# A change to a kernel

A Trainium2 kernel in Tile for eight cores. Each change is traced through the code before it is run; then its result is given, and at the end why.

## The inputs

From the reference program:

~~~python
D_MODEL = 1024
BATCH = 1
SEQ = 1024
DEPTH = 1
GRID_W = 64
CTX_LEN = 256
D_POOL = 1024
POOL_GROUPS = 4
POOL_WINDOWS = (2, 4, 8, 16)
POOL_GW = D_POOL // POOL_GROUPS
D_LRU = 1024
LRU_BLOCKS = 8
LRU_BW = D_LRU // LRU_BLOCKS
LRU_CONV_W = 4
LRU_C = 8.0
D_FF = 3 * D_MODEL
FFN_CONV_W = 3
N_MOD = 6
EPS = 1e-6
D_IN = D_POOL + 2 * D_LRU + 2 * D_MODEL
SPLITS = (D_POOL, D_POOL + D_LRU, D_POOL + 2 * D_LRU, D_POOL + 2 * D_LRU + D_MODEL)
kernel_name = 'hybrid_pool_rglru_convffn_dit_block'
_drawn_inputs = setup_float32
def setup_float32(seed: int = 0) -> dict:
    key = jax.random.key(0)
    ks = jax.random.split(key, 32)
    f32 = jnp.float32
    def nrm(k, shape, scale):
        return jax.random.normal(k, shape, f32) * scale
    p_lam = jax.random.uniform(ks[19], (DEPTH, 2, D_LRU), f32, 0.9, 0.999)
    return {
        'x': nrm(ks[0], (BATCH, SEQ, D_MODEL), 1.0),
        'c': nrm(ks[1], (BATCH, D_MODEL), 1.0),
        'ctx': nrm(ks[2], (BATCH, CTX_LEN, D_MODEL), 1.0),
        'c_ctx': nrm(ks[3], (D_MODEL,), 1.0),
        'w_mod': nrm(ks[4], (DEPTH, D_MODEL, N_MOD * D_MODEL), D_MODEL ** -0.5),
        'b_mod': nrm(ks[5], (DEPTH, N_MOD * D_MODEL), 0.01),
        'g_pre_mix': 1.0 + nrm(ks[6], (DEPTH, D_MODEL), 0.05),
        'g_post_mix': 1.0 + nrm(ks[7], (DEPTH, D_MODEL), 0.05),
        'g_pre_ffn': 1.0 + nrm(ks[8], (DEPTH, D_MODEL), 0.05),
        'g_post_ffn': 1.0 + nrm(ks[9], (DEPTH, D_MODEL), 0.05),
        'w_in': nrm(ks[10], (DEPTH, D_MODEL, D_IN), D_MODEL ** -0.5),
        'pool_w': nrm(ks[11], (DEPTH, POOL_GROUPS, POOL_GW, POOL_GW), POOL_GW ** -0.5),
        'pool_scale': 1.0 + nrm(ks[12], (DEPTH, D_POOL), 0.1),
        'lru_conv_w': nrm(ks[13], (DEPTH, LRU_CONV_W, D_LRU), LRU_CONV_W ** -0.5),
        'lru_conv_b': nrm(ks[14], (DEPTH, D_LRU), 0.01),
        'lru_wa': nrm(ks[15], (DEPTH, 2, LRU_BLOCKS, LRU_BW, LRU_BW), LRU_BW ** -0.5),
        'lru_ba': nrm(ks[16], (DEPTH, 2, D_LRU), 0.01),
        'lru_wx': nrm(ks[17], (DEPTH, 2, LRU_BLOCKS, LRU_BW, LRU_BW), LRU_BW ** -0.5),
        'lru_bx': nrm(ks[18], (DEPTH, 2, D_LRU), 0.01),
        'lru_lambda': jnp.log(p_lam) - jnp.log1p(-p_lam),
        'w_proj_pool': nrm(ks[20], (DEPTH, D_POOL, D_MODEL), D_POOL ** -0.5),
        'w_proj_lru': nrm(ks[21], (DEPTH, D_LRU, D_MODEL), D_LRU ** -0.5),
        'w_out': nrm(ks[22], (DEPTH, D_MODEL, D_MODEL), D_MODEL ** -0.5),
        'w_up': nrm(ks[23], (DEPTH, D_MODEL, 2 * D_FF), D_MODEL ** -0.5),
        'ffn_conv_w': nrm(ks[24], (DEPTH, FFN_CONV_W, FFN_CONV_W, 1, D_FF), 1.0 / FFN_CONV_W),
        'ffn_conv_b': nrm(ks[25], (DEPTH, D_FF), 0.01),
        'w_down': nrm(ks[26], (DEPTH, D_FF, D_MODEL), D_FF ** -0.5),
    }
def setup_float32(seed=0):
    import zlib
    import numpy as np
    out = dict(_drawn_inputs(seed))
    spreads = {}
    factors = {'ctx': 22.851,
     'b_mod': 3.164,
     'lru_conv_b': 6.088,
     'lru_ba': 64.0,
     'lru_bx': 39.628,
     'ffn_conv_b': 8.0}
    for name, (base, spread) in spreads.items():
        noise = np.random.default_rng([zlib.crc32(name.encode()), seed]).standard_normal(out[name].shape)
        drawn = base * np.exp(spread * noise) if base else spread * noise
        out[name] = __import__('jax').numpy.asarray(drawn.astype(out[name].dtype))
    for name, factor in factors.items():
        out[name] = (out[name] * factor).astype(out[name].dtype)
    return out
def setup_inputs():
    return {k: jnp.asarray(v).astype(jnp.bfloat16) for k, v in setup_float32(0).items()}
~~~

## The kernel

This version passes the check below. Parts that the changes do not touch are left out, as marked.

~~~python
import numpy as np
import ml_dtypes
import concourse.bass as bass
from concourse import mybir
from concourse.replica_groups import logical_to_physical_core_id, get_dma_mask_from_physical, CoreAddress
BF = mybir.dt.bfloat16
F32 = mybir.dt.float32
AF = mybir.ActivationFunctionType
OP = mybir.AluOpType
ET = mybir.EngineType
GROUPS = [list(range(8))]
ALL = ("core_a", "core_b", "hbm")
def input_shard_spec():
    return {
        "x": (None, ALL, None),
        "ctx": (None, ALL, None),
        "lru_conv_w": (None, None, ALL),
        "lru_conv_b": (None, ALL),
        "lru_wa": (None, None, ALL, None, None),
        "lru_wx": (None, None, ALL, None, None),
        "lru_ba": (None, None, ALL),
        "lru_bx": (None, None, ALL),
# ... lines 23 to 26 left out
def pool_factors():
    facs = []
    for w in (2, 4, 8, 16):
        def one(n):
            pos = np.arange(n)
            lo = np.clip(pos - w // 2, 0, n)
            hi = np.clip(pos + w - w // 2, 0, n)
            j = np.arange(n)
            m = ((j[None] >= lo[:, None]) & (j[None] < hi[:, None])).astype(np.float64)
            return m / (hi - lo)[:, None]
        r, c = one(16), one(64)
        p = np.arange(128)
        rr = np.stack([r[:, 2 * t + p // 64].T for t in range(8)], axis=1)
        cc = c[:, p % 64].T
        facs.append(np.concatenate([rr.reshape(128, 128), cc], axis=1))
    return np.stack(facs).astype(np.float32)
class Arena:
    def __init__(self, pool):
        self.pool, self.taken = pool, []
    def __call__(self, name, shape, dtype, first, last):
        size = int(np.prod(shape[1:])) * (4 if dtype == F32 else 2)
        size = (size + 31) // 32 * 32
        at = 0
        live = sorted((o, o + s) for o, s, f, l in self.taken if not (l < first or f > last))
        for lo, hi in live:
            if at + size <= lo:
                break
            at = max(at, hi)
        self.taken.append((at, size, first, last))
        return self.pool.tile(shape, dtype, name=name, offset=at)
    def top(self):
        return max(o + s for o, s, _, _ in self.taken)
def kernel(tc, ins, outs):
# ... lines 60 to 64 left out
    with tc.sbuf_pool(name="small", bufs=1) as sm, tc.sbuf_pool(name="arena", bufs=1) as big, \
            tc.psum_pool(name="psum", bufs=1) as pp, \
            tc.manual_schedule():
        A = Arena(big)
        uid = [0]
        def P(bank, dtype=F32, banks=1):
            uid[0] += 1
            n = banks * (512 if dtype == F32 else 1024)
            return pp.tile([128, n], dtype, name=f"ps{uid[0]}", offset=bank * 2048)
        def small(name, shape, dtype=F32):
            return sm.tile(shape, dtype, name=name)
        def after(inst, on):
            tc.add_manual_dep(inst.ins, on.ins.name, mybir.DependencyInfo(mybir.DependencyClass.Sync, mybir.DependencyReason.DATA),
                              reason="keep the DMA queues free for the exchange")
            return inst
        zeros = small("zeros", [128, 512], BF)
        nc.vector.memset(zeros[:], 0.0)
        ccol = small("ccol", [128, 16], BF)
        xown = small("xown", [128, 1024], BF)
        cown = small("cown", [32, 1024], BF)
        ident2 = small("ident2", [128, 2, 128], BF)
        ident, nident = ident2[:, 0, :], ident2[:, 1, :]
        nc.gpsimd.dma_start(out=xown[:], in_=ins["x"][0])
        nc.sync.dma_start(out=cown[:], in_=ins["ctx"][0])
        with nc.allow_non_contiguous_dma("two vectors of 1024 as columns"):
            nc.sync.dma_start(out=ccol[:, 0:8], in_=ins["c"][0].rearrange("(k p) -> p k", p=128))
            nc.sync.dma_start(out=ccol[:, 8:16], in_=ins["c_ctx"][:].rearrange("(k p) -> p k", p=128))
        nc.sync.dma_start(out=ident2[:], in_=ident_d[:, :, :].rearrange("a p c -> p a c"))
        pid = nc.sync.partition_id()
        wmod1 = A("wmod1", [128, 8, 256], BF, 0, 0)
        w_mod_v = ins["w_mod"][0].rearrange("(k p) c -> p k c", p=128)
        nc.sync.dma_start(out=wmod1[:], in_=w_mod_v[:, :, bass.ds(pid * 256, 256)])
        st_a = small("st_a", [21, 128], BF)
        st_b = small("st_b", [66, 128], BF)
        rows = {}
        nrow = {0: 0, 1: 0}
        def vrow(eng, which, key, ap, n):
            at = nrow[which]
            rows[key] = (which, at)
            eng.dma_start(out=(st_a, st_b)[which][at:at + n, :], in_=ap)
            nrow[which] += n
        vrow(nc.sync, 0, "b_mod1", ins["b_mod"][0, bass.ds(pid * 256, 256)].rearrange("(k p) -> k p", p=128), 2)
        vrow(nc.gpsimd, 0, "g_pre_mix", ins["g_pre_mix"][0].rearrange("(k p) -> k p", p=128), 8)
        vrow(nc.gpsimd, 0, "lam", ins["lru_lambda"][0], 2)
        vrow(nc.gpsimd, 0, "conv_w", ins["lru_conv_w"][0], 4)
        vrow(nc.gpsimd, 0, "conv_b", ins["lru_conv_b"][:, :], 1)
        vrow(nc.gpsimd, 0, "ba", ins["lru_ba"][0], 2)
        vrow(nc.gpsimd, 0, "bx", ins["lru_bx"][0], 2)
        win = [A(f"win{b}", [128, 8, 128], BF, 0, 2) for b in range(3)]
        wing = A("wing", [128, 8, 256], BF, 0, 2)
        w_in_v = ins["w_in"][0].rearrange("(k p) c -> p k c", p=128)
        def load_win(b):
            return nc.sync.dma_start(out=win[b][:], in_=w_in_v[:, :, bass.ds(pid * 128 + b * 1024, 128)])
        fac = small("fac", [128, 192])
        nc.sync.dma_start(out=fac[:], in_=fac_d[bass.ds(pid // 2, 1), :, :].rearrange("g p f -> (g p) f"))
        load_win(1)
        wa = small("wa", [128, 2, 128], BF)
        wx = small("wx", [128, 2, 128], BF)
        nc.sync.dma_start(out=wa[:], in_=ins["lru_wa"][0].rearrange("s o c d -> c (s o) d"))
        nc.sync.dma_start(out=wx[:], in_=ins["lru_wx"][0].rearrange("s o c d -> c (s o) d"))
        eps = small("eps", [128, 1])
        nc.vector.memset(eps[:], 1e-6)
        dummy = small("dummy", [128, 1])
        nc.scalar.activation(dummy[:], eps[:], AF.Tanh)
        def warm(n, bank):
            p = P(bank)
            for _ in range(n):
                nc.tensor.matmul(p[:], lhsT=zeros[:, 0:128], rhs=zeros[:], start=True, stop=True)
        warm(11, 7)
        vca = small("vca", [128, 21])
        vcb = small("vcb", [128, 66])
        def col(key, i=0, n=1):
            which, o = rows[key]
            return (vca, vcb)[which][:, o + i:o + i + n]
        ssq = small("ssq", [128, 2])
        junk = small("junk", [128, 1024], BF)
        junka = small("junka", [128, 1024], BF)
        rstd = small("rstd", [128, 2])
        sendh = [A(f"sendh{i}", [128, 2, 160], BF, 0, 2) for i in range(4)]
        nc.scalar.activation(junka[0:32, :], cown[:], AF.Square, accum_out=ssq[0:32, 1:2])
        cth = small("cth", [128, 16])
        nc.scalar.activation(cth[:], ccol[:], AF.Tanh, scale=0.5)
        csil = small("csil", [128, 16])
        csb = small("csb", [128, 2, 8], BF)
        nc.vector.scalar_tensor_tensor(csil[:], cth[:], 1.0, ccol[:], OP.add, OP.mult)
        nc.vector.tensor_scalar(csb[:].rearrange("p a k -> p (a k)"), csil[:], 0.5, None, OP.mult)
        nc.scalar.activation(dummy[:], eps[:], AF.Sqrt)
        nc.vector.scalar_tensor_tensor(junk[:], xown[:], 1.0, xown[:], OP.mult, OP.mult, accum_out=ssq[:, 0:1])
        nc.scalar.activation(rstd[:, 0:1], ssq[:, 0:1], AF.Sqrt, scale=1.0 / 1024, bias=eps[:])
        nc.scalar.activation(rstd[0:32, 1:2], ssq[0:32, 1:2], AF.Sqrt, scale=1.0 / 1024, bias=eps[0:32, :])
        dgx = small("dgx", [128, 128], BF)
        dgc = small("dgc", [32, 32], BF)
        nc.vector.reciprocal(rstd[:, 0:1], rstd[:, 0:1])
        nc.vector.tensor_scalar(dgx[:], ident, rstd[:, 0:1], None, OP.mult)
        nc.vector.reciprocal(rstd[0:32, 1:2], rstd[0:32, 1:2])
        nc.vector.tensor_scalar(dgc[:], ident2[0:32, 0, 0:32], rstd[0:32, 1:2], None, OP.mult)
        ptv = [P(3 + i)[:, 0:320].rearrange("p (k t) -> p k t", k=2) for i in range(4)]
        for k in range(8):
            nc.tensor.matmul(ptv[k // 2][:, k % 2, 0:128], lhsT=xown[:, k * 128:(k + 1) * 128], rhs=dgx[:], start=True, stop=True)
        for k in range(8):
            nc.tensor.matmul(ptv[k // 2][:, k % 2, 128:160], lhsT=cown[:, k * 128:(k + 1) * 128], rhs=dgc[:], start=True, stop=True)
        pva = P(1, BF)
        nc.tensor.transpose(pva[:, 0:21], st_a[:], ident[0:21, 0:21])
        pm = P(2)
        for b in range(2):
            for k in range(8):
                nc.tensor.matmul(pm[:, 2 * b:2 * b + 2], lhsT=wmod1[:, k, b * 128:(b + 1) * 128], rhs=csb[:, :, k],
                                 start=k == 0, stop=k == 7)
        warm(13, 7)
        nc.vector.tensor_copy(sendh[0][:], ptv[0])
        nc.scalar.copy(sendh[1][:], ptv[1])
        nc.vector.tensor_copy(vca[:], pva[:, 0:21])
        modl1 = small("modl1", [128, 2, 2])
        nc.vector.tensor_tensor(modl1[:], pm[:, 0:4].rearrange("p (b j) -> p b j", j=2),
                                col("b_mod1", 0, 2).unsqueeze(2).to_broadcast([128, 2, 2]), OP.add)
        nc.vector.tensor_copy(sendh[2][:], ptv[2])
        nc.scalar.copy(sendh[3][:], ptv[3])
        nssq = small("nssq", [128, 1])
        ssqe = small("ssqe", [128, 1])
        nc.vector.tensor_scalar(nssq[:], ssq[:, 0:1], -1.0, None, OP.mult)
        nc.vector.scalar_tensor_tensor(ssqe[:], ssq[:, 0:1], 1.0 / 1024, eps[:], OP.mult, OP.add)
        moda1 = small("moda1", [128, 8, 4])
        hK = ((0, 2), (2, 2), (4, 2), (6, 2))
        hA = [A(f"hA{i}", [128, 8, n, 160], BF, 0, 2) for i, (_, n) in enumerate(hK)]
        def hk(k):
            return hA[k // 2][:, :, k % 2, :]
        upc = A("upc", [128, 259], BF, 1, 2)
        upx = A("upx", [128, 1027], BF, 1, 2)
        pmat = A("pmat", [128, 8, 16, 64], BF, 0, 1)
        def make_pmat(eng, t):
            eng.tensor_tensor(pmat[:, t], fac[:, 128:192].unsqueeze(1).to_broadcast([128, 16, 64]),
                              fac[:, t * 16:(t + 1) * 16].unsqueeze(2).to_broadcast([128, 16, 64]), OP.mult)
        with tc.collective(replica_groups=GROUPS, shared_outs=[moda1[:]] + [h[:] for h in hA], sems=5) as cc:
            inc_m = cc.remote_dma_broadcast_einops(moda1[:], modl1[:].rearrange("p b j -> p (b j)"), remote_sem=cc.sems[4], repeat="R p f -> S p R f")
            for i, (k0, n) in enumerate(hK):
                inc = cc.remote_dma_broadcast_einops(hA[i][:].rearrange("p r k t -> p r (k t)"),
                                                     sendh[i][:].rearrange("p k t -> p (k t)"),
                                                     remote_sem=cc.sems[i], repeat="R p f -> S p R f")
            cc.wait_inc(cc.sems[4], inc_m, acquire=[moda1[:]])
            nc.gpsimd.memset(upc[:, 0:2], 0.0)
            nc.gpsimd.memset(upc[:, 258:259], 0.0)
            nc.gpsimd.memset(upx[:, 0:2], 0.0)
            nc.gpsimd.memset(upx[:, 1026:1027], 0.0)
            cc.wait_inc(cc.sems[0], inc, acquire=[hA[0][:]])
            make_pmat(nc.gpsimd, 6)
            for i in range(1, 4):
                cc.wait_inc(cc.sems[i], inc, acquire=[hA[i][:]])
        mod1 = moda1[:].rearrange("p r (b j) -> p (r b) j", j=2)
        lam = col("lam", 0, 2)
        nlam = small("nlam", [128, 2])
        nc.vector.tensor_scalar(nlam[:], lam, -1.0, None, OP.mult)
        alam = small("alam", [128, 2])
        nc.vector.tensor_tensor(alam[:], lam, nlam[:], OP.max)
        elam = small("elam", [128, 2])
        nc.scalar.activation(elam[:], alam[:], AF.Exp, scale=-1.0)
        llam = small("llam", [128, 2])
        nc.scalar.activation(llam[:], elam[:], AF.Ln, bias=1.0)
        nc.scalar.activation(dummy[:], eps[:], AF.Tanh)
        hba = small("hba", [128, 4])
        nc.vector.tensor_scalar(hba[:], col("ba", 0, 4), 0.5, None, OP.mult)
        cdiag = small("cdiag", [128, 4, 128], BF)
        for k in range(4):
            nc.vector.tensor_scalar(cdiag[:, k, :], ident, col("conv_w", k), None, OP.mult)
        make_pmat(nc.vector, 0)
        sc_x = small("sc_x", [128, 8])
        sc_c = small("sc_c", [128, 8])
        nc.vector.scalar_tensor_tensor(sc_x[:], mod1[:, 8:16, 0], 1.0, col("g_pre_mix", 0, 8), OP.add, OP.mult)
        nc.vector.scalar_tensor_tensor(sc_c[:], mod1[:, 8:16, 1], 1.0, col("g_pre_mix", 0, 8), OP.add, OP.mult)
        shb = small("shb", [128, 8, 2], BF)
        held = nc.vector.tensor_copy(shb[:], mod1[:, 0:8, :])
        def bc(v):
            return v.unsqueeze(2).to_broadcast([128, 8, 128])
        w1x = A("w1x", [128, 8, 128], BF, 0, 2)
        w1c = A("w1c", [128, 8, 128], BF, 0, 2)
        nc.vector.tensor_tensor(w1x[:], win[1][:], bc(sc_x[:]), OP.mult)
        nc.vector.tensor_tensor(w1c[:], win[1][:], bc(sc_c[:]), OP.mult)
        pb = P(2)
        for k in range(8):
            nc.tensor.matmul(pb[:, 0:2], lhsT=win[1][:, k, :], rhs=shb[:, k, :], start=k == 0, stop=k == 7)
        b1 = small("b1", [128, 2])
        nc.vector.tensor_copy(b1[:], pb[:, 0:2])
        spl = small("spl", [128, 2])
        nc.vector.scalar_tensor_tensor(spl[:], nlam[:], 0.0, llam[:], OP.max, OP.add)
        cs = small("cs", [128, 2])
        nc.vector.tensor_scalar(cs[:], spl[:], -4.0, None, OP.mult)
        ncs = small("ncs", [128, 2])
        nc.vector.tensor_scalar(ncs[:], spl[:], 4.0, None, OP.mult)
        for t in range(1, 4):
            make_pmat(nc.vector, t)
        after(load_win(0), held)
        nc.sync.dma_start(out=wing[:], in_=w_in_v[:, :, bass.ds(pid * 256 + 3072, 256)])
        load_win(2)
        vrow(nc.sync, 1, "b_mod2", ins["b_mod"][0, bass.ds(pid * 512 + 2048, 512)].rearrange("(k p) -> k p", p=128), 4)
        chain = []
        def paced(tile, src, n, lag=3):
            step = tile.shape[1] // n
            for q in range(n):
                d = nc.sync.dma_start(out=tile[:, q * step:(q + 1) * step], in_=src[:, q * step:(q + 1) * step])
                if len(chain) >= lag:
                    after(d, chain[-lag])
                chain.append(d)
        pw = A("pw", [128, 4, 2, 256], BF, 0, 3)
        paced(pw, ins["pool_w"][0].rearrange("g (i c) d -> c g i d", c=128), 1)
        wpp = A("wpp", [128, 8, 1024], BF, 0, 3)
        wpl = A("wpl", [128, 8, 1024], BF, 0, 3)
        for w, key in ((wpp, "w_proj_pool"), (wpl, "w_proj_lru")):
            paced(w, ins[key][0].rearrange("(k p) c -> p k c", p=128), 4)
        def hx(k, half):
            return hk(k)[:, half * 4:half * 4 + 4, 0:128]
        pu = [P(5), P(6), P(7)]
        for k in range(8):
            for half in range(2):
                nc.tensor.matmul(pu[1 + half][:], lhsT=w1x[:, k, :], rhs=hx(k, half), start=k == 0, stop=k == 7)
            nc.tensor.matmul(pu[0][:, :256], lhsT=w1c[:, k, :], rhs=hk(k)[:, :, 128:160], start=k == 0, stop=k == 7)
        nc.scalar.activation(upx[:, 2:514], pu[1][:], AF.Identity, bias=b1[:, 0:1])
        nc.vector.tensor_scalar(upx[:, 514:1026], pu[2][:], b1[:, 0:1], None, OP.add)
        nc.vector.tensor_scalar(upc[:, 2:258], pu[0][:, :256], b1[:, 1:2], None, OP.add)
        xc = A("xc", [128, 1536], BF, 1, 2)
        pcv = [P(0), P(1), P(2)]
        for p, o, n, src in ((pcv[2], 768, 512, lambda k: upx[:, 512 + k:1024 + k]), (pcv[1], 256, 512, lambda k: upx[:, k:k + 512]),
                             (pcv[0], 0, 256, lambda k: upc[:, k:k + 256])):
            for k in range(4):
                nc.tensor.matmul(p[:, :n], lhsT=cdiag[:, k, :], rhs=src(k), start=k == 0, stop=k == 3)
            if o == 256:
                nc.scalar.activation(xc[:, o:o + n], p[:, :n], AF.Identity, bias=col("conv_b"))
            else:
                nc.vector.tensor_scalar(xc[:, o:o + n], p[:, :n], col("conv_b"), None, OP.add)
        nc.gpsimd.tensor_tensor(win[0][:], win[0][:], bc(sc_x[:]), OP.mult)
        nc.gpsimd.tensor_copy(xc[:, 1280:1536], xc[:, 0:256])
        pup = [P(7), P(6)]
        def u_pool(tt):
            t = tt % 4
            for k in range(8):
                nc.tensor.matmul(pup[tt // 4][:, t * 128:(t + 1) * 128], lhsT=hk(k)[:, tt, 0:128],
                                 rhs=win[0][:, k, :], start=k == 0, stop=k == 7)
        u_pool(0)
# ... lines 301 to 309 left out
        def gate(w, d, bank):
            p = P(bank, banks=3)
            if d == 0:
                parts = ((256, 0, 256), (512, 256, 512), (1024, 768, 512))
                view = p[:, 256:1536]
            else:
                parts = ((0, 256, 512), (512, 768, 512), (1024, 0, 256))
                view = p[:, 0:1280]
            for po, xo, n in parts:
                nc.tensor.matmul(p[:, po:po + n], lhsT=w[:, d, :], rhs=xc[:, xo:xo + n], start=True, stop=True)
            return view
        xcd = (xc[:, 0:1280], xc[:, 256:1536])
        a, T, a2, ti = [], [], [], []
        for d in range(2):
            a.append(A(f"a{d}", [128, 1280], F32, 1, 2))
            T.append(A(f"T{d}", [128, 1280], BF, 1, 2))
            a2.append(A(f"a2{d}", [128, 1280], BF, 1, 2))
            ti.append(A(f"ti{d}", [128, 1280], BF, 1, 2))
        tr = [A(f"tr{d}", [128, 1280], F32, 1, 2) for d in range(2)]
        up = A("up", [128, 8, 128], BF, 1, 1)
        for d in range(2):
            nc.scalar.activation(tr[d][:], gate(wa, d, 3 - 3 * d), AF.Tanh, scale=0.5, bias=hba[:, d:d + 1])
            nc.scalar.activation(a[d][:], tr[d][:], AF.Exp, scale=cs[:, d:d + 1], bias=cs[:, d:d + 1])
            if d == 0:
                u_pool(2)
                u_pool(3)
                nc.vector.tensor_copy(up[:, 0:4, :].rearrange("p t c -> p (t c)"), pup[0][:])
        for d in range(2):
            nc.scalar.activation(T[d][:], tr[d][:], AF.Tanh, scale=ncs[:, d:d + 1], bias=ncs[:, d:d + 1])
        nc.gpsimd.tensor_tensor(wing[:, :, 128:256], wing[:, :, 128:256], bc(sc_x[:]), OP.mult)
        for t in (4, 5, 7):
            make_pmat(nc.vector, t)
        for tt in range(4, 8):
            u_pool(tt)
        nc.vector.tensor_copy(up[:, 4:8, :].rearrange("p t c -> p (t c)"), pup[1][:])
        nc.vector.tensor_tensor(win[2][:], win[2][:], bc(sc_x[:]), OP.mult)
        for d in range(2):
            nc.scalar.activation(ti[d][:], gate(wx, d, 3 - 3 * d), AF.Tanh, scale=0.5, bias=hba[:, 2 + d:3 + d])
        for d in range(2):
            nc.gpsimd.tensor_tensor(a2[d][:], a[d][:], a[d][:], OP.mult)
        for key, n in (("pool_scale", 8), ("g_post_mix", 8), ("g_pre_ffn", 8), ("g_post_ffn", 8)):
            vrow(nc.gpsimd, 1, key, ins[key][0].rearrange("(k p) -> k p", p=128), n)
        vrow(nc.gpsimd, 1, "fcw", ins["ffn_conv_w"][0].rearrange("a b o (k p) -> (a b o k) p", p=128), 27)
        vrow(nc.gpsimd, 1, "fcb", ins["ffn_conv_b"][0].rearrange("(k p) -> k p", p=128), 3)
        nc.vector.tensor_tensor(wing[:, :, 0:128], wing[:, :, 0:128], bc(sc_x[:]), OP.mult)
        nc.vector.scalar_tensor_tensor(a2[0][:], a2[0][:], 1.0, T[0][:], OP.add, OP.mult)
        send0 = A("send0", [128, 8, 128], BF, 1, 2)
        for half in range(2):
            p = P(7 - half)
            for t in range(8):
                nc.tensor.matmul(p[:], lhsT=up[:, t, :], rhs=pmat[:, t, half * 8:half * 8 + 8, :], start=t == 0, stop=False)
            for t in range(4):
                nc.tensor.matmul(p[:, t * 128:(t + 1) * 128], lhsT=up[:, half * 4 + t, :], rhs=nident, start=False, stop=t == 3)
            nc.vector.tensor_copy(send0[:, half * 4:(half + 1) * 4, :], p[:].rearrange("p (s t) -> p s t", s=4))
            if half == 0:
                nc.vector.tensor_scalar(ti[0][:], ti[0][:], 1.0, None, OP.add)
                nc.vector.scalar_tensor_tensor(a2[1][:], a2[1][:], 1.0, T[1][:], OP.add, OP.mult)
        nc.vector.tensor_tensor(ti[0][:], ti[0][:], xcd[0], OP.mult)
        for d in range(2):
            nc.scalar.activation(T[d][:], a2[d][:], AF.Sqrt, scale=0.25)
        nc.scalar.activation(dummy[:], eps[:], AF.Gelu_apprx_tanh)
        nc.vector.tensor_scalar(ti[1][:], ti[1][:], 1.0, None, OP.add)
        nc.vector.tensor_tensor(ti[1][:], ti[1][:], xcd[1], OP.mult)
        recv0 = A("recv0", [128, 8, 128], BF, 1, 3)
        def a2a(dst, src, f):
            with tc.collective(replica_groups=GROUPS, shared_outs=[dst[:]], sems=1) as cc:
                inc = cc.remote_dma_broadcast_einops(dst[:].rearrange(f), src, remote_sem=cc.sems[0], rearrange="R p S f -> S p R f")
                cc.wait_inc(cc.sems[0], inc, acquire=[dst[:]])
        a2a(recv0, send0[:], "p r t -> p r t")
        h = T
        nc.vector.tensor_tensor(ti[0][:], ti[0][:], T[0][:], OP.mult)
        nc.vector.tensor_tensor_scan(h[0][:], a[0][:], ti[0][:], 0.0, OP.mult, OP.add)
        nc.vector.tensor_tensor(ti[1][:], ti[1][:], T[1][:], OP.mult)
        nc.vector.tensor_tensor_scan(h[1][:, ::-1], a[1][:, ::-1], ti[1][:, ::-1], 0.0, OP.mult, OP.add)
        wmod2 = A("wmod2", [128, 8, 512], BF, 2, 3)
        paced(wmod2, w_mod_v[:, :, bass.ds(pid * 512 + 2048, 512)], 2)
        wout = A("wout", [128, 8, 1024], BF, 2, 3)
        w_out_v = ins["w_out"][0].rearrange("(k p) c -> p k c", p=128)
        paced(wout[:, 0:4], w_out_v[:, 0:4], 2)
        send1 = A("send1", [128, 8, 2, 128], BF, 1, 2)
        gl = A("gl", [128, 1024], BF, 1, 2)
        for b, bank in ((2, 3), (0, 0), (1, 6)):
            for half in range(2):
                p = P(bank + half)
                for k in range(8):
                    lhsT = wing[:, k, b * 128:(b + 1) * 128] if b < 2 else win[2][:, k, :]
                    nc.tensor.matmul(p[:], lhsT=lhsT, rhs=hx(k, half), start=k == 0, stop=k == 7)
                if b == 2:
                    nc.scalar.activation(gl[:, half * 512:(half + 1) * 512], p[:], AF.Gelu_apprx_tanh, bias=bg[:, 2:3])
                else:
                    sent = nc.scalar.activation(send1[:, half * 4:(half + 1) * 4, b, :], p[:].rearrange("p (s t) -> p s t", s=4), AF.Tanh,
                                         scale=0.5, bias=bg[:, b:b + 1])
        recv1 = A("recv1", [128, 8, 2, 128], BF, 1, 3)
        recv2 = A("recv2", [128, 8, 128], BF, 1, 3)
# ... lines 404 to 408 left out
        pvb = P(5, BF)
        nc.tensor.transpose(pvb[:, 0:66], st_b[:], ident[0:66, 0:66])
        nc.vector.tensor_copy(vcb[:], pvb[:, 0:66])
        pm2 = P(2)
        for b in range(4):
            for k in range(8):
                nc.tensor.matmul(pm2[:, b:b + 1], lhsT=wmod2[:, k, b * 128:(b + 1) * 128], rhs=csb[:, 0, k:k + 1],
                                 start=k == 0, stop=k == 7)
        nc.vector.tensor_tensor(modl2[:], pm2[:, 0:4], col("b_mod2", 0, 4), OP.add)
        with tc.collective(replica_groups=GROUPS, shared_outs=[recv1[:], recv2[:], moda2[:]], sems=3) as cc:
            inc2 = cc.remote_dma_broadcast_einops(recv2[:], send2[:].rearrange("p (s t) -> p s t", s=8), remote_sem=cc.sems[0],
                                                  rearrange="R p S f -> S p R f")
# ... lines 421 to 447 left out
        def project(w, src, gate0, dst, bank):
            for half in range(2):
                p = P(bank + half)
                for j4 in range(4):
                    j = half * 4 + j4
                    for k in range(8):
                        nc.tensor.matmul(p[:, j4 * 128:(j4 + 1) * 128], lhsT=w[:, k, j * 128:(j + 1) * 128], rhs=src[:, k, :],
                                         start=k == 0, stop=k == 7)
                r = gate0 + half * 2
# ... lines 457 to 461 left out
        project(wpl, recv2, 4, m2, 0)
        nc.scalar.activation(dummy[:], eps[:], AF.Sqrt)
        sc_f = small("sc_f", [128, 8])
        gp1 = small("gp1", [128, 8], BF)
# ... lines 466 to 470 left out
        def gain_row(gi, bank):
            for half in range(2):
                p = P(bank + half)
                for k in range(4):
                    kk = half * 4 + k
                    nc.tensor.matmul(p[:, k * 128:(k + 1) * 128], lhsT=(gp1, gp2)[gi][:, kk:kk + 1].to_broadcast([128, 128]), rhs=ident, start=True, stop=True)
                nc.scalar.copy(grow[gi][:, half * 512:(half + 1) * 512], p[:])
        gain_row(0, 2)
        def part_rstd(parts, scale, name, beside=None):
            n = len(parts)
            sq = small(f"sq_{name}", [128, n])
            bs = small(f"bs_{name}", [128, n])
            r = small(f"r_{name}", [128, 1])
            for i, part in enumerate(parts):
                nc.scalar.activation(junka[:, :part.shape[-1]], part, AF.Square, accum_out=sq[:, i:i + 1])
                if beside:
                    beside(i)
                if i < n - 1:
                    nc.vector.scalar_tensor_tensor(bs[:, i:i + 1], sq[:, i:i + 1], scale, eps[:] if i == 0 else bs[:, i - 1:i], OP.mult, OP.add)
            nc.scalar.activation(r[:], sq[:, n - 1:n], AF.Sqrt, scale=scale, bias=bs[:, n - 2:n - 1])
            nc.vector.reciprocal(r[:], r[:])
            return r
        mixcols = ((0, 256), (256, 512), (512, 768), (768, 896), (896, 1024))
        pmx = [P(b) for b in (6, 7, 4, 5, 0)]
        n_ = len(mixcols)
        v = A("v", [128, 1024], BF, 3, 4)
        sm_, sx_, sv_, bm, sxv, svv = (small(n, [128, n_]) for n in ("sm_", "sx_", "sv_", "bm", "sxv", "svv"))
        for i, (c0, c1) in enumerate(mixcols):
            for k in range(8):
                nc.tensor.matmul(pmx[i][:, :c1 - c0], lhsT=mT[k // 4][:, k % 4, :], rhs=wout[:, k, c0:c1], start=k == 0, stop=k == 7)
        warm(9, 1)
        for i, (c0, c1) in enumerate(mixcols):
            pi = pmx[i][:, :c1 - c0]
            j = slice(i, i + 1)
            nc.vector.tensor_tensor(v[:, c0:c1], pi, grow[0][:, c0:c1], OP.mult)
            nc.scalar.activation(junka[:, c0:c1], pi, AF.Square, accum_out=sm_[:, j])
            nc.scalar.activation(junka[:, c0:c1], v[:, c0:c1], AF.Square, accum_out=sv_[:, j])
            nc.vector.scalar_tensor_tensor(junk[:, c0:c1], v[:, c0:c1], 2.0, xown[:, c0:c1], OP.mult, OP.mult, accum_out=sx_[:, j])
            if i < n_ - 1:
                nc.vector.scalar_tensor_tensor(bm[:, j], sm_[:, j], 1.0 / 4096, eps[:] if i == 0 else bm[:, i - 1:i], OP.mult, OP.add)
            if i > 0:
                nc.vector.tensor_tensor(sxv[:, j], sx_[:, 0:1] if i == 1 else sxv[:, i - 1:i], sx_[:, j], OP.add)
                if i < n_ - 1:
                    nc.vector.tensor_tensor(svv[:, j], sv_[:, 0:1] if i == 1 else svv[:, i - 1:i], sv_[:, j], OP.add)
        r1, r2, sq2 = (small(n, [128, 1]) for n in ("r1", "r2", "sq2"))
        l_ = slice(n_ - 1, n_)
        nc.scalar.activation(r1[:], sm_[:, l_], AF.Sqrt, scale=1.0 / 4096, bias=bm[:, n_ - 2:n_ - 1])
        nc.vector.tensor_tensor(svv[:, l_], svv[:, n_ - 2:n_ - 1], sv_[:, l_], OP.add)
        nc.vector.reciprocal(r1[:], r1[:])
        nc.vector.scalar_tensor_tensor(sq2[:], svv[:, l_], r1[:], sxv[:, l_], OP.mult, OP.add)
        nc.vector.scalar_tensor_tensor(sq2[:], sq2[:], r1[:], nssq[:], OP.mult, OP.max)
        nc.scalar.activation(r2[:], sq2[:], AF.Sqrt, scale=1.0 / 1024, bias=ssqe[:])
        nc.scalar.activation(dummy[:], eps[:], AF.Gelu_apprx_tanh)
        nc.vector.reciprocal(r2[:], r2[:])
        dg2 = small("dg2", [128, 128], BF)
        dg12 = small("dg12", [128, 128], BF)
        nc.vector.tensor_scalar(dg2[:], ident, r2[:], None, OP.mult)
        nc.vector.tensor_scalar(dg12[:], ident, r1[:], r2[:], OP.mult, OP.mult)
        kK = ((0, 1), (1, 2), (3, 2), (5, 3))
        h2T = [A(f"h2T{i}", [128, n, 128], BF, 3, 4) for i, (_, n) in enumerate(kK)]
        h2A = [A(f"h2A{i}", [128, 8, n, 128], BF, 3, 4) for i, (_, n) in enumerate(kK)]
        kchunk = {k0 + j: (i, j) for i, (k0, n) in enumerate(kK) for j in range(n)}
        pt = [P(i) for i in range(4)]
        for k in range(8):
            at = pt[(k // 4) * 2 + k % 2][:, (k % 4) // 2 * 128:((k % 4) // 2 + 1) * 128]
            nc.tensor.matmul(at, lhsT=xown[:, k * 128:(k + 1) * 128], rhs=dg2[:], start=True, stop=False)
            nc.tensor.matmul(at, lhsT=v[:, k * 128:(k + 1) * 128], rhs=dg12[:], start=False, stop=True)
        for k in range(8):
            at = pt[(k // 4) * 2 + k % 2][:, (k % 4) // 2 * 128:((k % 4) // 2 + 1) * 128]
            i, j = kchunk[k]
            if k % 2 == 0:
                nc.vector.tensor_scalar(h2T[i][:, j, :], at, sc_f[:, k:k + 1], sh2[:, k:k + 1], OP.mult, OP.add)
            else:
                last = nc.scalar.activation(h2T[i][:, j, :], at, AF.Identity, scale=sc_f[:, k:k + 1], bias=sh2[:, k:k + 1])
        warm(6, 5)
        with tc.collective(replica_groups=GROUPS, shared_outs=[t[:] for t in h2A], sems=4) as cc:
            for i in range(4):
                inc = cc.remote_dma_broadcast_einops(h2A[i][:].rearrange("p r k t -> p r (k t)"), h2T[i][:].rearrange("p k t -> p (k t)"),
# ... lines 549 to 551 left out
        x1 = A("x1", [128, 1024], F32, 3, 5)
        nc.vector.scalar_tensor_tensor(x1[:], v[:], r1[:], xown[:], OP.mult, OP.add)
        wdn = [A(f"wdn{i}", [128, 4, 1024], BF, 3, 5) for i in range(6)]
        w_dn_v = ins["w_down"][0].rearrange("(k p) c -> p k c", p=128)
        for i in range(6):
            d = nc.sync.dma_start(out=wdn[i][:], in_=w_dn_v[:, i * 4:(i + 1) * 4, :])
            after(d, sent if i < 2 else chain[-2])
            chain.append(d)
        PE_TAPS = ((1, 4, 7), (1, 4, 7), (1, 4, 7))
        fdiag = small("fdiag", [128, 4, 3, 128], BF)
        for b in range(3):
            for i, t in enumerate(PE_TAPS[b]):
                nc.gpsimd.tensor_scalar(fdiag[:, i, b, :], ident, col("fcw", t * 3 + b), 0.0, OP.mult, OP.add)
        gp = [A(f"gp{b}", [128, 18, 66], BF, 4, 4) for b in range(3)]
        for b in range(3):
            nc.gpsimd.memset(gp[b][:], 0.0)
        yall = A("yall", [128, 4, 8, 256], BF, 4, 5)
        nc.gpsimd.memset(yall[:].rearrange("p a b c -> p (a b c)"), 0.0)
# ... lines 570 to 573 left out
        def h2x(k, half):
            i, j = kchunk[k]
            return h2A[i][:, half * 4:half * 4 + 4, j, :]
        def up_mm(b, hh, bank):
            p = [P(bank), P(bank + 1)]
            for k in range(8):
                for half in range(2):
                    nc.tensor.matmul(p[half][:], lhsT=wup[:, k, hh, b * 128:(b + 1) * 128], rhs=h2x(k, half), start=k == 0, stop=k == 7)
            return p
        def evac_g(b, p):
            for half in range(2):
                nc.scalar.copy(gp[b][:, 1 + half * 8:9 + half * 8, 1:65], p[half][:].rearrange("p (r c) -> p r c", r=8))
        def evac_u(b, p):
            for half in range(2):
                nc.scalar.copy(us[b][:, half * 512:(half + 1) * 512], p[half][:])
        def tap(b, t, lo=0, n=16):
            return gp[b][:, lo + t // 3:lo + t // 3 + n, t % 3:t % 3 + 64]
        def conv_pe(b, bank):
            p = [P(bank), P(bank + 1)]
            for half in range(2):
                for i, t in enumerate(PE_TAPS[b]):
                    nc.tensor.matmul(p[half][:], lhsT=fdiag[:, i, b, :], rhs=tap(b, t, half * 8, 8), start=i == 0, stop=i == len(PE_TAPS[b]) - 1)
            return p
# ... lines 597 to 612 left out
        def glu(b):
            nc.vector.tensor_tensor(ge[b][:], ge[b][:], us[b][:], OP.mult)
            a2a(gur[b], ge[b][:].rearrange("p (s t) -> p s t", s=8), "p r t -> p r t")
# ... lines 616 to 621 left out
        c0 = conv_pe(0, 6)
        g2 = up_mm(2, 0, 4)
        evac_g(2, g2)
        c1 = conv_pe(1, 0)
# ... lines 626 to 669 left out
~~~

## The check

Each version is built for the chip and then run in the instruction-level simulator with its race detector on. The run must end, and the outputs must be finite and agree with the reference within bounds. A version can fail by a data race, a semaphore race, a deadlock, NaN or inf, wrong values, a read of memory that it has not written, or a refusal by the build. The simulator fills memory that was never written with NaN and refuses most reads of bytes that still belong to an earlier tile. Tile gives a tile its slot at its first write; tiles of one tag take their slots in the order in which the code first writes them, while other ready work may be reordered; a deadlock over slots is found when the kernel is built.

## Change 1, to the kernel above

~~~diff
--- before.py
+++ after.py
@@ -79,16 +79,15 @@
             return inst
         zeros = small("zeros", [128, 512], BF)
         nc.vector.memset(zeros[:], 0.0)
-        ccol = small("ccol", [128, 16], BF)
+        crow = small("crow", [16, 128], BF)
         xown = small("xown", [128, 1024], BF)
         cown = small("cown", [32, 1024], BF)
         ident2 = small("ident2", [128, 2, 128], BF)
         ident, nident = ident2[:, 0, :], ident2[:, 1, :]
-        nc.gpsimd.dma_start(out=xown[:], in_=ins["x"][0])
+        nc.sync.dma_start(out=crow[0:8, :], in_=ins["c"][0].rearrange("(k p) -> k p", p=128))
+        nc.sync.dma_start(out=crow[8:16, :], in_=ins["c_ctx"][:].rearrange("(k p) -> k p", p=128))
+        nc.sync.dma_start(out=xown[:], in_=ins["x"][0])
         nc.sync.dma_start(out=cown[:], in_=ins["ctx"][0])
-        with nc.allow_non_contiguous_dma("two vectors of 1024 as columns"):
-            nc.sync.dma_start(out=ccol[:, 0:8], in_=ins["c"][0].rearrange("(k p) -> p k", p=128))
-            nc.sync.dma_start(out=ccol[:, 8:16], in_=ins["c_ctx"][:].rearrange("(k p) -> p k", p=128))
         nc.sync.dma_start(out=ident2[:], in_=ident_d[:, :, :].rearrange("a p c -> p a c"))
         pid = nc.sync.partition_id()
         wmod1 = A("wmod1", [128, 8, 256], BF, 0, 0)
@@ -141,28 +140,29 @@
         junka = small("junka", [128, 1024], BF)
         rstd = small("rstd", [128, 2])
         sendh = [A(f"sendh{i}", [128, 2, 160], BF, 0, 2) for i in range(4)]
-        nc.scalar.activation(junka[0:32, :], cown[:], AF.Square, accum_out=ssq[0:32, 1:2])
-        cth = small("cth", [128, 16])
-        nc.scalar.activation(cth[:], ccol[:], AF.Tanh, scale=0.5)
-        csil = small("csil", [128, 16])
+        cth = small("cth", [16, 128])
+        nc.scalar.activation(cth[:], crow[:], AF.Tanh, scale=0.5)
+        csil = small("csil", [16, 128])
+        csr = small("csr", [16, 128], BF)
         csb = small("csb", [128, 2, 8], BF)
-        nc.vector.scalar_tensor_tensor(csil[:], cth[:], 1.0, ccol[:], OP.add, OP.mult)
-        nc.vector.tensor_scalar(csb[:].rearrange("p a k -> p (a k)"), csil[:], 0.5, None, OP.mult)
+        nc.vector.scalar_tensor_tensor(csil[:], cth[:], 1.0, crow[:], OP.add, OP.mult)
+        nc.vector.tensor_scalar(csr[:], csil[:], 0.5, None, OP.mult)
         nc.scalar.activation(dummy[:], eps[:], AF.Sqrt)
+        pcs = P(0, BF)
+        nc.tensor.transpose(pcs[:, 0:16], csr[:], ident[0:16, 0:16])
+        nc.scalar.copy(csb[:].rearrange("p a k -> p (a k)"), pcs[:, 0:16])
         nc.vector.scalar_tensor_tensor(junk[:], xown[:], 1.0, xown[:], OP.mult, OP.mult, accum_out=ssq[:, 0:1])
+        sqc = small("sqc", [32, 2])
+        nc.scalar.activation(junka[0:32, 0:512], cown[:, 0:512], AF.Square, accum_out=sqc[:, 0:1])
         nc.scalar.activation(rstd[:, 0:1], ssq[:, 0:1], AF.Sqrt, scale=1.0 / 1024, bias=eps[:])
-        nc.scalar.activation(rstd[0:32, 1:2], ssq[0:32, 1:2], AF.Sqrt, scale=1.0 / 1024, bias=eps[0:32, :])
+        nc.scalar.activation(junka[0:32, 512:1024], cown[:, 512:1024], AF.Square, accum_out=sqc[:, 1:2])
+        nc.vector.scalar_tensor_tensor(sqc[:, 0:1], sqc[:, 0:1], 1.0 / 1024, eps[0:32, :], OP.mult, OP.add)
+        nc.scalar.activation(rstd[0:32, 1:2], sqc[:, 1:2], AF.Sqrt, scale=1.0 / 1024, bias=sqc[:, 0:1])
         dgx = small("dgx", [128, 128], BF)
         dgc = small("dgc", [32, 32], BF)
         nc.vector.reciprocal(rstd[:, 0:1], rstd[:, 0:1])
         nc.vector.tensor_scalar(dgx[:], ident, rstd[:, 0:1], None, OP.mult)
-        nc.vector.reciprocal(rstd[0:32, 1:2], rstd[0:32, 1:2])
-        nc.vector.tensor_scalar(dgc[:], ident2[0:32, 0, 0:32], rstd[0:32, 1:2], None, OP.mult)
         ptv = [P(3 + i)[:, 0:320].rearrange("p (k t) -> p k t", k=2) for i in range(4)]
-        for k in range(8):
-            nc.tensor.matmul(ptv[k // 2][:, k % 2, 0:128], lhsT=xown[:, k * 128:(k + 1) * 128], rhs=dgx[:], start=True, stop=True)
-        for k in range(8):
-            nc.tensor.matmul(ptv[k // 2][:, k % 2, 128:160], lhsT=cown[:, k * 128:(k + 1) * 128], rhs=dgc[:], start=True, stop=True)
         pva = P(1, BF)
         nc.tensor.transpose(pva[:, 0:21], st_a[:], ident[0:21, 0:21])
         pm = P(2)
@@ -170,15 +170,19 @@
             for k in range(8):
                 nc.tensor.matmul(pm[:, 2 * b:2 * b + 2], lhsT=wmod1[:, k, b * 128:(b + 1) * 128], rhs=csb[:, :, k],
                                  start=k == 0, stop=k == 7)
+        for k in range(8):
+            nc.tensor.matmul(ptv[k // 2][:, k % 2, 0:128], lhsT=xown[:, k * 128:(k + 1) * 128], rhs=dgx[:], start=True, stop=True)
+        nc.vector.tensor_copy(vca[:], pva[:, 0:21])
+        nc.vector.reciprocal(rstd[0:32, 1:2], rstd[0:32, 1:2])
+        nc.vector.tensor_scalar(dgc[:], ident2[0:32, 0, 0:32], rstd[0:32, 1:2], None, OP.mult)
+        for k in range(8):
+            nc.tensor.matmul(ptv[k // 2][:, k % 2, 128:160], lhsT=cown[:, k * 128:(k + 1) * 128], rhs=dgc[:], start=True, stop=True)
         warm(13, 7)
-        nc.vector.tensor_copy(sendh[0][:], ptv[0])
-        nc.scalar.copy(sendh[1][:], ptv[1])
-        nc.vector.tensor_copy(vca[:], pva[:, 0:21])
         modl1 = small("modl1", [128, 2, 2])
         nc.vector.tensor_tensor(modl1[:], pm[:, 0:4].rearrange("p (b j) -> p b j", j=2),
                                 col("b_mod1", 0, 2).unsqueeze(2).to_broadcast([128, 2, 2]), OP.add)
-        nc.vector.tensor_copy(sendh[2][:], ptv[2])
-        nc.scalar.copy(sendh[3][:], ptv[3])
+        for i in range(4):
+            (nc.vector.tensor_copy if i % 2 == 0 else nc.scalar.copy)(sendh[i][:], ptv[i])
         nssq = small("nssq", [128, 1])
         ssqe = small("ssqe", [128, 1])
         nc.vector.tensor_scalar(nssq[:], ssq[:, 0:1], -1.0, None, OP.mult)
@@ -225,7 +229,6 @@
         cdiag = small("cdiag", [128, 4, 128], BF)
         for k in range(4):
             nc.vector.tensor_scalar(cdiag[:, k, :], ident, col("conv_w", k), None, OP.mult)
-        make_pmat(nc.vector, 0)
         sc_x = small("sc_x", [128, 8])
         sc_c = small("sc_c", [128, 8])
         nc.vector.scalar_tensor_tensor(sc_x[:], mod1[:, 8:16, 0], 1.0, col("g_pre_mix", 0, 8), OP.add, OP.mult)
@@ -249,7 +252,7 @@
         nc.vector.tensor_scalar(cs[:], spl[:], -4.0, None, OP.mult)
         ncs = small("ncs", [128, 2])
         nc.vector.tensor_scalar(ncs[:], spl[:], 4.0, None, OP.mult)
-        for t in range(1, 4):
+        for t in range(4):
             make_pmat(nc.vector, t)
         after(load_win(0), held)
         nc.sync.dma_start(out=wing[:], in_=w_in_v[:, :, bass.ds(pid * 256 + 3072, 256)])
@@ -368,8 +371,8 @@
         for d in range(2):
             nc.scalar.activation(T[d][:], a2[d][:], AF.Sqrt, scale=0.25)
         nc.scalar.activation(dummy[:], eps[:], AF.Gelu_apprx_tanh)
-        nc.vector.tensor_scalar(ti[1][:], ti[1][:], 1.0, None, OP.add)
-        nc.vector.tensor_tensor(ti[1][:], ti[1][:], xcd[1], OP.mult)
+        nc.gpsimd.tensor_scalar(ti[1][:], ti[1][:], 1.0, 1.0, OP.add, OP.mult)
+        nc.gpsimd.tensor_tensor(ti[1][:], ti[1][:], xcd[1], OP.mult)
         recv0 = A("recv0", [128, 8, 128], BF, 1, 3)
         def a2a(dst, src, f):
             with tc.collective(replica_groups=GROUPS, shared_outs=[dst[:]], sems=1) as cc:
@@ -490,34 +493,36 @@
             nc.scalar.activation(r[:], sq[:, n - 1:n], AF.Sqrt, scale=scale, bias=bs[:, n - 2:n - 1])
             nc.vector.reciprocal(r[:], r[:])
             return r
-        mixcols = ((0, 256), (256, 512), (512, 768), (768, 896), (896, 1024))
-        pmx = [P(b) for b in (6, 7, 4, 5, 0)]
+        mixcols = ((0, 320), (320, 640), (640, 896), (896, 1024))
+        pmx = [P(b) for b in (6, 7, 4, 5)]
         n_ = len(mixcols)
         v = A("v", [128, 1024], BF, 3, 4)
-        sm_, sx_, sv_, bm, sxv, svv = (small(n, [128, n_]) for n in ("sm_", "sx_", "sv_", "bm", "sxv", "svv"))
+        sm_, sx_, sv_ = (small(n, [128, n_]) for n in ("sm_", "sx_", "sv_"))
+        bm, sxv, svv, r1, r2, sq2 = (small(n, [128, 1]) for n in ("bm", "sxv", "svv", "r1", "r2", "sq2"))
         for i, (c0, c1) in enumerate(mixcols):
             for k in range(8):
                 nc.tensor.matmul(pmx[i][:, :c1 - c0], lhsT=mT[k // 4][:, k % 4, :], rhs=wout[:, k, c0:c1], start=k == 0, stop=k == 7)
         warm(9, 1)
+        def sum_xv(i):
+            c = slice(*mixcols[i])
+            nc.vector.scalar_tensor_tensor(junk[:, c], v[:, c], 2.0, xown[:, c], OP.mult, OP.mult, accum_out=sx_[:, i:i + 1])
         for i, (c0, c1) in enumerate(mixcols):
             pi = pmx[i][:, :c1 - c0]
-            j = slice(i, i + 1)
             nc.vector.tensor_tensor(v[:, c0:c1], pi, grow[0][:, c0:c1], OP.mult)
-            nc.scalar.activation(junka[:, c0:c1], pi, AF.Square, accum_out=sm_[:, j])
-            nc.scalar.activation(junka[:, c0:c1], v[:, c0:c1], AF.Square, accum_out=sv_[:, j])
-            nc.vector.scalar_tensor_tensor(junk[:, c0:c1], v[:, c0:c1], 2.0, xown[:, c0:c1], OP.mult, OP.mult, accum_out=sx_[:, j])
+            nc.scalar.activation(junka[:, c0:c1], pi, AF.Square, accum_out=sm_[:, i:i + 1])
             if i < n_ - 1:
-                nc.vector.scalar_tensor_tensor(bm[:, j], sm_[:, j], 1.0 / 4096, eps[:] if i == 0 else bm[:, i - 1:i], OP.mult, OP.add)
-            if i > 0:
-                nc.vector.tensor_tensor(sxv[:, j], sx_[:, 0:1] if i == 1 else sxv[:, i - 1:i], sx_[:, j], OP.add)
-                if i < n_ - 1:
-                    nc.vector.tensor_tensor(svv[:, j], sv_[:, 0:1] if i == 1 else svv[:, i - 1:i], sv_[:, j], OP.add)
-        r1, r2, sq2 = (small(n, [128, 1]) for n in ("r1", "r2", "sq2"))
-        l_ = slice(n_ - 1, n_)
-        nc.scalar.activation(r1[:], sm_[:, l_], AF.Sqrt, scale=1.0 / 4096, bias=bm[:, n_ - 2:n_ - 1])
-        nc.vector.tensor_tensor(svv[:, l_], svv[:, n_ - 2:n_ - 1], sv_[:, l_], OP.add)
+                nc.scalar.activation(junka[:, c0:c1], v[:, c0:c1], AF.Square, accum_out=sv_[:, i:i + 1])
+            sum_xv(i)
+            if i == n_ - 2:
+                nc.vector.reduce_sum(bm[:], sm_[:, 0:n_ - 1], axis=mybir.AxisListType.X)
+                nc.vector.scalar_tensor_tensor(bm[:], bm[:], 1.0 / 4096, eps[:], OP.mult, OP.add)
+        nc.scalar.activation(r1[:], sm_[:, n_ - 1:n_], AF.Sqrt, scale=1.0 / 4096, bias=bm[:])
+        c = slice(*mixcols[-1])
+        nc.vector.scalar_tensor_tensor(junk[:, c], v[:, c], 1.0, v[:, c], OP.mult, OP.mult, accum_out=sv_[:, n_ - 1:n_])
+        nc.vector.reduce_sum(sxv[:], sx_[:], axis=mybir.AxisListType.X)
+        nc.vector.reduce_sum(svv[:], sv_[:], axis=mybir.AxisListType.X)
         nc.vector.reciprocal(r1[:], r1[:])
-        nc.vector.scalar_tensor_tensor(sq2[:], svv[:, l_], r1[:], sxv[:, l_], OP.mult, OP.add)
+        nc.vector.scalar_tensor_tensor(sq2[:], svv[:], r1[:], sxv[:], OP.mult, OP.add)
         nc.vector.scalar_tensor_tensor(sq2[:], sq2[:], r1[:], nssq[:], OP.mult, OP.max)
         nc.scalar.activation(r2[:], sq2[:], AF.Sqrt, scale=1.0 / 1024, bias=ssqe[:])
         nc.scalar.activation(dummy[:], eps[:], AF.Gelu_apprx_tanh)
~~~

### Trace

1. Hunks in order.
 - `ccol` [128,16] becomes `crow` [16,128]. The `xown` load moves from the gpsimd to the sync queue, and two row DMAs fill `crow`.
 - `cth`, `csil` and the new `csr` are [16,128]. A transpose through bank 0 (`pcs`) and a scalar copy fill `csb`.
 - The context sum of squares goes to the new `sqc` [32,2] instead of `ssq[0:32, 1:2]`.
 - The `ptv` matmuls (banks 3 to 6) move behind the `pm` group. The `vca` copy, `dgc` and the `sendh` copies are reordered.
 - `make_pmat(nc.vector, 0)` moves into `range(4)`.
 - The `ti[1]` add and multiply move to gpsimd.
 - `mixcols` has four chunks in banks 6, 7, 4, 5. `bm`, `sxv`, `svv` become [128,1] and are filled by `reduce_sum`.

2. Layout of `csb`. `crow[0:8, :]` takes `"(k p) -> k p"`, so row k column p is c[128k+p]; `crow[8:16, :]` does the same for `c_ctx`. All 16 rows are written before Tanh reads them. The transpose writes `pcs[p, r]` = `csr[r, p]` with r = 8a+k, which is the flattening `"p a k -> p (a k)"`. For a=1, k=7, r=15: c_ctx[896+p], as before. The value 0.5·(tanh+1)·c is rounded to bf16 once in `csr`, and a transpose carries it unchanged.

3. Is the new transpose legal? Input, identity and output are all BF: `P(0, BF)` is 1024×2 = 2048 bytes, one bank. The Trainium skill's PSUM page states that a transpose of 2-byte elements writes in pairs to whole words, correctly placed for unit step and even runs. Here 16 columns start at byte 0, so each lands right. The scalar engine may read bf16 from PSUM. All 16 input partitions are real data, so no NaN enters `pcs`.

4. Could the early part wait in a circle? By engine, in code order:
 - Scalar: Tanh, dummy Sqrt, `csb` copy (waits for the transpose), Square of half 0, Sqrt to `rstd[:, 0:1]` (waits for vector's `ssq`), Square of half 1, Sqrt to `rstd[0:32, 1:2]` (waits for vector's `sqc` update).
 - Vector: `csil`, `csr`, `ssq`, `sqc` update (waits for half 0), reciprocal, `dgx`, `vca` (waits for `pva`), second reciprocal, `dgc`.
 - PE: warm, `pcs`, `pva`, `pm`, the x matmuls, the context matmuls, warm.
 Every wait points to something earlier in this listing: `pcs` needs only `csr` and `ident2`; `pva` needs `st_a`, which DMAs fill; `pm` needs `csb` and `wmod1`. The graph has no loop.

5. `rstd` for the context. Columns 0:512 and 512:1024 give `sqc[:, 0:1]` and `sqc[:, 1:2]`. The vector op makes column 0 equal S0/1024 + eps, and Sqrt forms S1/1024 + that. This equals the former mean plus eps. Does the half 1 Square, writing column 1, race with the vector update of column 0? The bytes differ, and the final Sqrt needs both writers.

6. Is `ssq[0:32, 1:2]`, now unwritten, still read? The printed readers are `nssq`, `ssqe` and the first Sqrt, all on `ssq[:, 0:1]`, which the vector accumulator fills for all 128 rows. No printed line reads column 1.

7. `ptv`. For k=0 the x matmul writes bank 3 columns 0:128; for k=1 columns 160:288; for k=7 bank 6 columns 160:288. The context ones fill 128:160 and 288:320. Each is `start=True, stop=True`, so clearing `has_written` for the bank destroys no open sum. All 320 columns exist before `sendh[i]` is copied. While PE fills banks 3 to 6, vector reads bank 1 (`vca`) and scalar's `csb` read of bank 0 has ended, because `pm` needed it. `pm` itself ran its b=0 group to `stop` before b=1 in bank 2, with nothing else there. `modl1` reads `vca` after its copy.

8. `xown` now comes by HWDGE. Source and tile are bf16, so no cast is asked for, which the Trainium skill's DMA page reserves for gpsimd. The readers are the `ssq` op, the x matmuls, the x sums and `x1`; each follows the load in program order and so gets its wait.

9. `make_pmat` for t=0 comes later but before the `send0` matmuls that read `pmat[:, t]`: vector makes 0 to 3 here and 4, 5, 7 below, gpsimd makes 6. All eight are covered. `fac` is loaded long before.

10. `ti[1]` on gpsimd. `tensor_scalar(..., 1.0, 1.0, OP.add, OP.mult)` gives ti+1. Both operands are SBUF tiles, so the ban on PSUM for gpsimd is not touched. Its input comes from the scalar Tanh over `gate(wx, 1, 0)`, issued earlier. The second op reads what the first wrote on the same partitions, hence the same Q7 cores, and `xc[:, 256:1536]`, including 1280:1536 copied by gpsimd on those same partitions. Can vector's `ti[1] * T[1]` overtake it? It reads `ti[1]` across engines, a tracked dependency. The `a2a` behind it on gpsimd is delayed only; neither op needs anything from that exchange.

11. The mix chunks: 320+320+256+128 = 1024, and 320 fp32 is 1280 bytes, inside a bank. Banks 6, 7, 4, 5 are distinct, and `warm(9, 1)` uses bank 1. Dropping the fifth chunk drops the use of bank 0. Per trip:
 - i=0: v, `sm_[0]`, `sv_[0]`, `sx_[0]`.
 - i=2: the same, then `bm` = sum of `sm_[:, 0:3]`, scaled, plus eps; all three columns are written.
 - i=3: v, `sm_[3]`, `sx_[3]`, no scalar `sv_`.
 After the loop vector writes `sv_[3]` from v·v, then both four-column sums run. No column is read unwritten. `reduce_sum` writes fp32 from fp32, so no low-precision output arises.

12. Is the arithmetic kept? r1 = sqrt(`sm_[3]`/4096 + `bm`), inverted. `sq2` = (svv·r1 + sxv)·r1, then max with -ssq: unchanged except for summation order. Vector and scalar both read `pi` in one bank; Tile's tracker orders two engines on a bank. `junk` columns 896:1024 are written twice, both by vector and never read as data. The name `c` rebound at kernel level is not the `c0`/`c1` used elsewhere, and `sum_xv` has its own.

13. Space: the small pool grows by 224 (`crow`), 448+448 (`cth`, `csil`), 256 (`csr`) and 8 (`sqc`) bytes before padding, about 1.4 KiB; no arena call changes in size or span. The total cannot be formed, because tiles in the left-out lines are missing.

14. Weighing. No fault followed from the printed lines. The riskiest new access is the `csb` path through bank 0. It closes with `nc.scalar.copy(csb[:]..., pcs[:, 0:16])`, placed in code before the `pm` matmuls that read it, in the order the former layout had. What remains is the unformed space total and the left-out lines. The forecast is that the version passes.

Verdict before the run: it passes the check (chance of passing: 88 in 100).

### Result

The version passed the check.

## Why change 1 passed

A near version read memory that it had not written, or went out of bounds:

~~~text
concourse.bass_interp.WorkerFailure: Worker process crashed during simulation: 1 (exit code 1), 2 (exit code 1), 3 (exit code 1), 4 (exit code 1), 5 (exit code 1), 6 (exit code 1), 7 (exit code 1), 8 (exit code 1)
Worker 1 raised RuntimeError: Attempt to read data for sbuf tensor dgc_185 (id: 39) accessed memory that's uninitialized
(The other workers' errors are in this exception's `raised`, and on stderr.)
~~~

From that version to this one:

~~~diff
--- before.py
+++ after.py
@@ -173,10 +173,10 @@
         for k in range(8):
             nc.tensor.matmul(ptv[k // 2][:, k % 2, 0:128], lhsT=xown[:, k * 128:(k + 1) * 128], rhs=dgx[:], start=True, stop=True)
+        nc.vector.tensor_copy(vca[:], pva[:, 0:21])
+        nc.vector.reciprocal(rstd[0:32, 1:2], rstd[0:32, 1:2])
+        nc.vector.tensor_scalar(dgc[:], ident2[0:32, 0, 0:32], rstd[0:32, 1:2], None, OP.mult)
         for k in range(8):
             nc.tensor.matmul(ptv[k // 2][:, k % 2, 128:160], lhsT=cown[:, k * 128:(k + 1) * 128], rhs=dgc[:], start=True, stop=True)
         warm(13, 7)
-        nc.vector.tensor_copy(vca[:], pva[:, 0:21])
-        nc.vector.reciprocal(rstd[0:32, 1:2], rstd[0:32, 1:2])
-        nc.vector.tensor_scalar(dgc[:], ident2[0:32, 0, 0:32], rstd[0:32, 1:2], None, OP.mult)
         modl1 = small("modl1", [128, 2, 2])
         nc.vector.tensor_tensor(modl1[:], pm[:, 0:4].rearrange("p (b j) -> p b j", j=2),
~~~

The easiest place to break was the context normaliser `dgc`. The change moves its two vector lines and the eight matmuls that read it, so their order in the code had to be kept. In the passing version `nc.vector.tensor_scalar(dgc[:], ident2[0:32, 0, 0:32], rstd[0:32, 1:2], None, OP.mult)` stands before the loop with `lhsT=cown[...]` and `rhs=dgc[:]`. The Tile pages say that dependencies come from tile access history. A matmul traced after that write therefore waits for it.

The near version had the same instructions, but the `vca` copy, the second reciprocal and the `dgc` write stood after the loop and after `warm(13, 7)`. The matmuls were then traced as the first accesses to `dgc`, so no write was there to wait for. The later write could only be ordered behind them. The message, "Attempt to read data for sbuf tensor dgc_185 ... accessed memory that's uninitialized", names that tile but not the reading instruction. The reader is likely the first context matmul, since those eight are the only printed readers of `dgc`. Moving the three lines ahead of the loop is the whole difference.

The `vca` copy moved with them, but its reader `modl1` comes later in both versions, so only `dgc` lost its writer.

On a chip. No chip run of this version is shown, and a pass in the simulator leaves that open.

The trace in hindsight. Step 4 came nearest: its vector list ends in `dgc`, and its PE list has the context matmuls, but beyond its general sentence about waits it does not check by name that the write precedes its reader in the code. Step 7 takes up those matmuls without asking who writes `dgc`. Step 14 names the `csb` path as riskiest; the near run points to `dgc`.

Step 4 is false in "points to something earlier in this listing": scalar's `csb` copy waits for a transpose listed later, under PE. It is earlier in code order.

Step 12 is false in "written twice": the `ssq` operation also writes all of `junk`, so columns 896:1024 have three printed writes.

Step 8's list of `xown` readers does not name the later matmuls with `rhs=dg2[:]`; they too follow the load in the code.

Step 13 is false in "about 1.4 KiB" before padding: it leaves out that `sm_`, `sx_` and `sv_` shrink from 20 to 16 bytes each and `bm`, `sxv` and `svv` from 20 to 4, 60 bytes together, so the growth is 1324 bytes, about 1.3 KiB. It left the space total open; the pass settles that it builds. Steps 12 and 13 could not see the left-out lines.

To carry over. When a change moves a small tile's writer and the matmuls that read it, check in program order that the writing line stands before the first reader, because Tile makes the reader wait only for writes already traced.
